# Final layer norm of the last tile: variance, square root and reciprocal folded into four partition quadrants, then spread back over all partitions by TensorE

A Trainium2 kernel in raw Bass, reviewed for correctness before it was run.

## The reference

~~~python
import jax
import jax.numpy as jnp
from jax import lax
import numpy as np
D_MODEL = 1024
BATCH = 1
SEQ = 2048
DEPTH = 1
DEC_BATCH = 1
DEC_SEQ = 32
PAST_LEN = 4096
CHUNK = 64
HEAD_DIM = 64
N_HEADS = 8
N_KV_HEADS = 2
GROUP = N_HEADS // N_KV_HEADS
ATTN_WIDTH = N_HEADS * HEAD_DIM
KV_WIDTH = N_KV_HEADS * HEAD_DIM
CONV_WIDTH = D_MODEL // 2
MIX_WIDTH = ATTN_WIDTH + CONV_WIDTH
IN_COLS = ATTN_WIDTH + 2 * KV_WIDTH + 2 * CONV_WIDTH
WINDOW = 128
WINDOW_CHUNKS = WINDOW // CHUNK
ROT_DIM = HEAD_DIM // 4
ROPE_THETA = 500000.0
ATTN_SCALE = HEAD_DIM ** -0.5
CONV_K = 31
FFN_CONV_K = 3
D_FF = 2816
PLE_DIM = 256
LN_EPS = 1e-5
DEEPNORM_ALPHA = (2.0 * DEPTH) ** 0.25
DEEPNORM_BETA = (8.0 * DEPTH) ** -0.25
kernel_name = 'hybrid_streaming_conformer_swa_step'
def _layer_norm(x, g, b):
    xf = x.astype(jnp.float32)
    mu = jnp.mean(xf, axis=-1, keepdims=True)
    var = jnp.mean(jnp.square(xf - mu), axis=-1, keepdims=True)
    y = (xf - mu) * lax.rsqrt(var + LN_EPS) * g.astype(jnp.float32) + b.astype(jnp.float32)
    return y.astype(x.dtype)
def _partial_rotary(x, pos):
    half = ROT_DIM // 2
    inv_freq = ROPE_THETA ** (-jnp.arange(half, dtype=jnp.float32) * (2.0 / ROT_DIM))
    ang = pos.astype(jnp.float32)[:, None] * inv_freq[None, :]
    cos = jnp.cos(ang)[None, :, None, :]
    sin = jnp.sin(ang)[None, :, None, :]
    xr = x[..., :ROT_DIM].astype(jnp.float32)
    x1, x2 = xr[..., :half], xr[..., half:]
    rot = jnp.concatenate([x1 * cos - x2 * sin, x2 * cos + x1 * sin], axis=-1).astype(x.dtype)
    return jnp.concatenate([rot, x[..., ROT_DIM:]], axis=-1)
def _causal_dwconv(x_ext, w, b):
    y = lax.conv_general_dilated(
        x_ext, w[:, None, :].astype(x_ext.dtype), window_strides=(1,), padding='VALID',
        dimension_numbers=('NWC', 'WIO', 'NWC'), feature_group_count=x_ext.shape[-1])
    return y + b.astype(y.dtype)
def _sink_softmax(scores, sinks):
    s = sinks.astype(jnp.float32).reshape(N_KV_HEADS, GROUP, 1, 1)
    m = jnp.maximum(jnp.max(scores, axis=-1, keepdims=True), s)
    p = jnp.exp(scores - m)
    return p / (jnp.sum(p, axis=-1, keepdims=True) + jnp.exp(s - m))
def _window_attn_prompt(q, k, v, sinks):
    b, s = q.shape[0], q.shape[1]
    n_chunks = s // CHUNK
    qc = q.reshape(b, n_chunks, CHUNK, N_KV_HEADS, GROUP, HEAD_DIM)
    kc = k.reshape(b, n_chunks, CHUNK, N_KV_HEADS, HEAD_DIM)
    vc = v.reshape(b, n_chunks, CHUNK, N_KV_HEADS, HEAD_DIM)
    def shift(t, n):
        if n == 0:
            return t
        return jnp.concatenate([jnp.zeros_like(t[:, :n]), t[:, :-n]], axis=1)
    shifts = range(WINDOW_CHUNKS - 1, -1, -1)
    k_band = jnp.concatenate([shift(kc, n) for n in shifts], axis=2)
    v_band = jnp.concatenate([shift(vc, n) for n in shifts], axis=2)
    band_shift = WINDOW_CHUNKS - 1 - jnp.arange(WINDOW) // CHUNK
    valid = jnp.arange(n_chunks)[:, None] >= band_shift[None, :]
    scores = jnp.einsum('bcqkgd,bcjkd->bckgqj', qc, k_band).astype(jnp.float32) * ATTN_SCALE
    scores = jnp.where(valid[None, :, None, None, None, :], scores, -jnp.inf)
    probs = _sink_softmax(scores, sinks).astype(v.dtype)
    out = jnp.einsum('bckgqj,bcjkd->bcqkgd', probs, v_band)
    return out.reshape(b, s, ATTN_WIDTH)
def _window_attn_sample(q, k_all, v_all, q_pos, k_pos, sinks):
    b, t = q.shape[0], q.shape[1]
    qg = q.reshape(b, t, N_KV_HEADS, GROUP, HEAD_DIM)
    q_chunk = q_pos // CHUNK
    k_chunk = k_pos // CHUNK
    valid = (k_chunk[None, :] <= q_chunk[:, None]) & (k_chunk[None, :] > q_chunk[:, None] - WINDOW_CHUNKS)
    scores = jnp.einsum('btkgd,bjkd->bkgtj', qg, k_all).astype(jnp.float32) * ATTN_SCALE
    scores = jnp.where(valid, scores, -jnp.inf)
    probs = _sink_softmax(scores, sinks).astype(v_all.dtype)
    out = jnp.einsum('bkgtj,bjkd->btkgd', probs, v_all)
    return out.reshape(b, t, ATTN_WIDTH)
def _layer(x, p, cache, w_in, attn_sinks, conv_dw_w, conv_dw_b, conv_ln_g, conv_ln_b, w_out,
           ln1_g, ln1_b, w_up, ffn_dw_w, ffn_dw_b, w_down, ln2_g, ln2_b, w_pe, w_pg, b_pg):
    b, t = x.shape[0], x.shape[1]
    proj = x @ w_in
    o1 = ATTN_WIDTH
    o2 = o1 + KV_WIDTH
    o3 = o2 + KV_WIDTH
    q = proj[..., :o1].reshape(b, t, N_HEADS, HEAD_DIM)
    k = proj[..., o1:o2].reshape(b, t, N_KV_HEADS, HEAD_DIM)
    v = proj[..., o2:o3].reshape(b, t, N_KV_HEADS, HEAD_DIM)
    u = proj[..., o3:]
    if cache is None:
        pos = jnp.arange(t, dtype=jnp.int32)
    else:
        pos = PAST_LEN + jnp.arange(t, dtype=jnp.int32)
    q = _partial_rotary(q, pos)
    k = _partial_rotary(k, pos)
    if cache is None:
        attn = _window_attn_prompt(q, k, v, attn_sinks)
        new_k = k[:, -WINDOW:]
        new_v = v[:, -WINDOW:]
        conv_prev = jnp.zeros((b, CONV_K - 1, CONV_WIDTH), x.dtype)
        ffn_prev = jnp.zeros((b, FFN_CONV_K - 1, 2 * D_FF), x.dtype)
    else:
        cache_k, cache_v, conv_prev, ffn_prev = cache
        n_cached = cache_k.shape[1]
        k_all = jnp.concatenate([cache_k, k], axis=1)
        v_all = jnp.concatenate([cache_v, v], axis=1)
        k_pos = jnp.concatenate([PAST_LEN - n_cached + jnp.arange(n_cached, dtype=jnp.int32), pos])
        attn = _window_attn_sample(q, k_all, v_all, pos, k_pos, attn_sinks)
        new_k = k_all[:, -WINDOW:]
        new_v = v_all[:, -WINDOW:]
    c_in = u[..., :CONV_WIDTH] * jax.nn.sigmoid(u[..., CONV_WIDTH:])
    c_ext = jnp.concatenate([conv_prev, c_in], axis=1)
    c = _causal_dwconv(c_ext, conv_dw_w, conv_dw_b)
    c = jax.nn.silu(_layer_norm(c, conv_ln_g, conv_ln_b))
    new_conv = c_ext[:, -(CONV_K - 1):]
    mix = jnp.concatenate([attn, c], axis=-1) @ w_out
    h = _layer_norm(DEEPNORM_ALPHA * x + mix, ln1_g, ln1_b)
    up = h @ w_up
    up_ext = jnp.concatenate([ffn_prev, up], axis=1)
    upc = _causal_dwconv(up_ext, ffn_dw_w, ffn_dw_b)
    f = (jax.nn.silu(upc[..., :D_FF]) * upc[..., D_FF:]) @ w_down
    new_ffn = up_ext[:, -(FFN_CONV_K - 1):]
    ple = jax.nn.sigmoid(h @ w_pg + b_pg) * (p @ w_pe)
    y = _layer_norm(DEEPNORM_ALPHA * h + f + ple, ln2_g, ln2_b)
    return y, (new_k, new_v, new_conv, new_ffn)
def setup_inputs(seed: int = 0) -> dict:
    key = jax.random.key(seed)
    ks = jax.random.split(key, 26)
    def nrm(k, shape, scale):
        return jax.random.normal(k, shape, jnp.float32) * scale
    return {
        'x_prompt': nrm(ks[0], (BATCH, SEQ, D_MODEL), 1.0),
        'x_sample': nrm(ks[1], (DEC_BATCH, DEC_SEQ, D_MODEL), 1.0),
        'p_prompt': nrm(ks[2], (DEPTH, BATCH, SEQ, PLE_DIM), 1.0),
        'p_sample': nrm(ks[3], (DEPTH, DEC_BATCH, DEC_SEQ, PLE_DIM), 1.0),
        'cache_attn_k': nrm(ks[4], (DEPTH, DEC_BATCH, WINDOW, N_KV_HEADS, HEAD_DIM), 1.0),
        'cache_attn_v': nrm(ks[5], (DEPTH, DEC_BATCH, WINDOW, N_KV_HEADS, HEAD_DIM), 1.0),
        'state_conv': nrm(ks[6], (DEPTH, DEC_BATCH, CONV_K - 1, CONV_WIDTH), 0.5),
        'state_ffn_conv': nrm(ks[7], (DEPTH, DEC_BATCH, FFN_CONV_K - 1, 2 * D_FF), 1.0),
        'w_in': nrm(ks[8], (DEPTH, D_MODEL, IN_COLS), D_MODEL ** -0.5),
        'attn_sinks': nrm(ks[9], (DEPTH, N_HEADS), 0.5),
        'conv_dw_w': nrm(ks[10], (DEPTH, CONV_K, CONV_WIDTH), CONV_K ** -0.5),
        'conv_dw_b': nrm(ks[11], (DEPTH, CONV_WIDTH), 0.02),
        'conv_ln_g': 1.0 + nrm(ks[12], (DEPTH, CONV_WIDTH), 0.02),
        'conv_ln_b': nrm(ks[13], (DEPTH, CONV_WIDTH), 0.02),
        'w_out': nrm(ks[14], (DEPTH, MIX_WIDTH, D_MODEL), MIX_WIDTH ** -0.5 * DEEPNORM_BETA),
        'ln1_g': 1.0 + nrm(ks[15], (DEPTH, D_MODEL), 0.02),
        'ln1_b': nrm(ks[16], (DEPTH, D_MODEL), 0.02),
        'w_up': nrm(ks[17], (DEPTH, D_MODEL, 2 * D_FF), D_MODEL ** -0.5),
        'ffn_dw_w': nrm(ks[18], (DEPTH, FFN_CONV_K, 2 * D_FF), FFN_CONV_K ** -0.5),
        'ffn_dw_b': nrm(ks[19], (DEPTH, 2 * D_FF), 0.02),
        'w_down': nrm(ks[20], (DEPTH, D_FF, D_MODEL), D_FF ** -0.5 * DEEPNORM_BETA),
        'ln2_g': 1.0 + nrm(ks[21], (DEPTH, D_MODEL), 0.02),
        'ln2_b': nrm(ks[22], (DEPTH, D_MODEL), 0.02),
        'w_pe': nrm(ks[23], (DEPTH, PLE_DIM, D_MODEL), PLE_DIM ** -0.5 * DEEPNORM_BETA),
        'w_pg': nrm(ks[24], (DEPTH, D_MODEL, D_MODEL), D_MODEL ** -0.5),
        'b_pg': nrm(ks[25], (DEPTH, D_MODEL), 0.02),
    }
def reference(x_prompt, x_sample, p_prompt, p_sample, cache_attn_k, cache_attn_v, state_conv,
              state_ffn_conv, w_in, attn_sinks, conv_dw_w, conv_dw_b, conv_ln_g, conv_ln_b, w_out,
              ln1_g, ln1_b, w_up, ffn_dw_w, ffn_dw_b, w_down, ln2_g, ln2_b, w_pe, w_pg, b_pg):
    h_p = x_prompt
    h_s = x_sample
    st_prompt = []
    st_sample = []
    for i in range(DEPTH):
        weights = (w_in[i], attn_sinks[i], conv_dw_w[i], conv_dw_b[i], conv_ln_g[i], conv_ln_b[i],
                   w_out[i], ln1_g[i], ln1_b[i], w_up[i], ffn_dw_w[i], ffn_dw_b[i], w_down[i],
                   ln2_g[i], ln2_b[i], w_pe[i], w_pg[i], b_pg[i])
        h_p, sp = _layer(h_p, p_prompt[i], None, *weights)
        h_s, ss = _layer(h_s, p_sample[i],
                         (cache_attn_k[i], cache_attn_v[i], state_conv[i], state_ffn_conv[i]),
                         *weights)
        st_prompt.append(sp)
        st_sample.append(ss)
    k_prompt = jnp.stack([s[0] for s in st_prompt])
    v_prompt = jnp.stack([s[1] for s in st_prompt])
    conv_prompt = jnp.stack([s[2] for s in st_prompt])
    ffn_prompt = jnp.stack([s[3] for s in st_prompt])
    k_sample = jnp.stack([s[0] for s in st_sample])
    v_sample = jnp.stack([s[1] for s in st_sample])
    conv_sample = jnp.stack([s[2] for s in st_sample])
    ffn_sample = jnp.stack([s[3] for s in st_sample])
    return (h_p, h_s, k_prompt, v_prompt, conv_prompt, ffn_prompt, k_sample, v_sample, conv_sample, ffn_sample)
_drawn_inputs = setup_inputs
def setup_inputs(seed=0):
    import zlib
    import numpy as np
    out = dict(_drawn_inputs(seed))
    spreads = {}
    factors = {'attn_sinks': 32.859,
     'conv_dw_b': 6.604,
     'conv_ln_g': 21.598,
     'conv_ln_b': 21.584,
     'ln1_g': 2.805,
     'ln1_b': 2.827,
     'ffn_dw_b': 7.32,
     'ln2_g': 7.561,
     'ln2_b': 7.76,
     'b_pg': 64.0}
    for name, (base, spread) in spreads.items():
        noise = np.random.default_rng([zlib.crc32(name.encode()), seed]).standard_normal(out[name].shape)
        drawn = base * np.exp(spread * noise) if base else spread * noise
        out[name] = jnp.asarray(drawn.astype(out[name].dtype))
    for name, factor in factors.items():
        out[name] = (out[name] * factor).astype(out[name].dtype)
    return out
~~~

## The kernel before

This version passed the check below.

Parts that the change does not touch are left out, as marked.

~~~python
import numpy as np
import concourse.bass as bass
from concourse import mybir
F32 = mybir.dt.float32
F32R = mybir.dt.float32r
ALU = mybir.AluOpType
ACT = mybir.ActivationFunctionType
AX = mybir.AxisListType
P = 128
D_MODEL, SEQ, DEC, PAST = 1024, 2048, 32, 4096
CHUNK, HD, N_HEADS, N_KV, WINDOW = 64, 64, 8, 2, 128
ROT, THETA = HD // 4, 500000.0
ATTN_W, KV_W, CONV_W = N_HEADS * HD, N_KV * HD, D_MODEL // 2
CONV_K, FFN_K, D_FF, PLE = 31, 3, 2816, 256
EPS, ALPHA, SCALE = 1e-5, 2.0 ** 0.25, HD ** -0.5
TOKENS = SEQ + DEC
KB = D_MODEL // P
HB = ATTN_W // P
FB = D_FF // P
PB = PLE // P
HALO, FHALO = CONV_K - 1, FFN_K - 1
NEG = -1e30
LENS = [384, 448, 448, 448, 320]
NT = len(LENS)
LAST = NT - 1
STARTS = [sum(LENS[:t]) for t in range(NT)]
GAP = LENS[LAST]
SMP = GAP + FHALO
WIDTH = LENS[:LAST] + [SMP + DEC]
WM = max(WIDTH)
COLS = SEQ + FHALO + DEC
K_CACHE = CHUNK + GAP
K_SMP = K_CACHE + CHUNK
K_COLS = max(CHUNK + WM, K_SMP + DEC)
G_STATE = HALO + GAP
G_SMP = G_STATE + HALO
G_END = G_SMP + DEC
G_COLS = HALO + WM
UNITS = [-(-n // P) for n in LENS[:LAST]] + [-(-LENS[LAST] // P) + 1]
# ... lines 40 to 44 left out
PARAM_COLS = _at
GLU = list(range(2 * HB))
KVQ = list(range(2 * HB, 2 * HB + 2 + HB))
IN_K, IN_V, IN_Q = 2 * HB, 2 * HB + 1, 2 * HB + 2
LATE = [IN_K] + list(range(IN_Q, IN_Q + HB))
N_IN = IN_Q + HB
PARTS = [list(range(0, 8)), list(range(8, 16)), list(range(16, FB))]
PANEL = {"in": 0, "out": N_IN, "pg": N_IN + KB, "u": N_IN + 2 * KB, "d": N_IN + 2 * KB + 2 * FB,
         "pe": N_IN + 2 * KB + 2 * FB + 3 * KB}
PANELS = PANEL["pe"] + KB
MAIN = ("in", "out", "u", "d", "pg", "pe")
MB, WS, RS, FS, XS = 5, 4, 3, 9, 2
CONV_BANK, AUX = 5, 6
X1_LOW_BEHIND, ATT_LOW_BEHIND = (6, 10), 2 * N_IN - 1 - len(LATE) + WS - 1
RUNNING = (("ln1", 0), ("ln1", LAST))
SPREAD = (("ln2", LAST - 1),)
def plan():
# ... lines 62 to 130 left out
    for i in range(NT):
# ... lines 132 to 155 left out
        if i == 0:
            one = {0: ("sqtree", 0), 1: ("var", "root", "scale", "affine", 1), 2: (2, "lo"), 3: (3,), 4: (4,)}
            for name in ("mean", "centre", "square"):
                stage(name, "ln1", 0)
        for n, g in enumerate(fill):
            stage(*g)
            for name in one.get(n, ()):
# ... lines 163 to 168 left out
            if 1 <= i < LAST and n in (3, 5):
                stage("x_split" if n == 3 else "x_low", i + 1)
        late = {0: [("mean",), ("centre",)], 1: [("square",)], 2: [("sqtree",)], 4: [("var",), ("root",), ("scale", 0, 1)],
                5: [("scale", 2, 3), ("affine", 0)], 6: [("affine", 1)], 8: [("affine", 2, 3)]}
        slots = [[("u", i, 2 * j), ("u", i, 2 * j + 1)] for j in range(9)]
        slots += [[("d", i, 0, 2 * k), ("d", i, 0, 2 * k + 1)] for k in range(4)]
# ... lines 175 to 180 left out
        split = None
        for k, two_groups in enumerate(slots):
            for g in two_groups:
                stage(*g)
# ... lines 185 to 204 left out
                    stage(name, "ln2", i - 1, *some)
    for m in range(KB):
        stage("d", LAST, 2, m)
        if 0 < m < KB - 1:
            stage("last_run", m)
    stage("last_mean")
    stage("tree", "ln2", LAST)
    stage("last_norm")
    return out
PLAN = plan()
ORDER = [e for e in PLAN if e[0] in MAIN]
NUM = {e: n for n, e in enumerate(ORDER)}
PIECED = (("cln", 0), ("ln2", LAST))
HALVES = 4
LN_NO = {e[1:]: n for n, e in enumerate([e for e in PLAN if e[0] == "tree"])}
LAST_NO = LN_NO["ln2", LAST]
LAST_ACT = 5
PIECES = [slice(k, k + 2) for k in range(0, KB, 2)]
GROUPS = len(ORDER)
assert len(NUM) == GROUPS == NT * PANELS
def cast_behind(n):
    return min(n + (WS - 1 if n < 6 else WS if n < 8 else WS + 1), GROUPS)
SUM_NO = {e: n for n, e in enumerate([e for e in LN_NO if e not in PIECED])}
assert LN_NO["cln", 0] == 0
def signals(n):
    return sum(HB if e == ("cln", 0) else len(pieces(*e)) for e in list(LN_NO)[:n])
def ready_before(t):
    return sum(len(pieces("ln1", i)) for i in range(t))
def pieces(name, t):
    return PIECES if (name, t) in RUNNING + SPREAD else [slice(0, HB if name == "cln" else KB)]
END = signals(LAST_NO)
def panel_of(e):
    return PANEL[e[0]] + (e[2] * KB + e[3] if e[0] == "d" else e[2])
def blocks_in(e):
    return len(PARTS[e[2]]) if e[0] == "d" else PB if e[0] == "pe" else KB
def f_slot(t, j):
    return (t * (FB + PB) + j) % FS
def unit_no(t, u):
    return sum(UNITS[:t]) + u
class Chain:
    def __init__(self, eng, sem):
        self.eng, self.sem, self.n = eng, sem, 0
    def step(self, ins):
        ins.then_inc(self.sem, 1)
        self.n += 1
    def wait(self):
        self.eng.wait_ge(self.sem, self.n)
def build(nc, I, O):
    sem = nc.alloc_semaphore
    at = [-(-nc.sbuf_base // 32) * 32]
    def place(name, cols, dt=F32, offset=None):
# ... lines 256 to 290 left out
    sq_base = at[0]
    sq = place("sq", [KB, WM])
    prob = place("prob", [N_HEADS, P], offset=sq_base)
    prob_t = place("prob_t", [N_HEADS, P], offset=sq_base + N_HEADS * P * 4)
    v_tok = place("v_tok", [8, P], offset=sq_base + 2 * N_HEADS * P * 4)
    small_base = sq_base + (2 * N_HEADS + 8) * P * 4
    smx, smax, snm, ssk, ssum, sesk, sden, sinv = (
        place(name, [N_HEADS], offset=small_base + 32 * n)
        for n, name in enumerate(("smx", "smax", "snm", "ssk", "ssum", "sesk", "sden", "sinv")))
    assert (2 * N_HEADS + 8) * P + 8 * N_HEADS <= KB * WM
    par = place("par", [PARAM_COLS])
    u_state = place("u_state", [2 * FB, FHALO])
    u_last = place("u_last", [2, 2 * FB, FHALO])
    ident = place("ident", [P])
    mean8 = place("mean8", [P])
    mean4 = place("mean4", [P])
    u_prev = place("u_prev", [2, 2 * FB, FHALO])
    zero = place("zero", [HB, FHALO])
    eps = place("eps", [1])
    spare = place("spare", [1])
    assert at[0] <= nc.sbuf_usable_end, (at[0], nc.sbuf_usable_end)
    ps = nc.alloc_psum_tensor("ps", [P, 8, 512], F32)
    def prm(name, k=0):
        return par[:, PARAMS[name] + k:PARAMS[name] + k + 1]
    pe_main = sem("pe_main")
    raw_in = [sem(f"raw_in{k}") for k in range(RS)]
    w_hi_done, w_lo_done = sem("w_hi_done"), sem("w_lo_done")
    first_hi, first_lo = sem("first_hi"), sem("first_lo")
    const_in, const_set, zero_set, state_in, cache_in = (
        sem(n) for n in ("const_in", "const_set", "zero_set", "state_in", "cache_in"))
    x_in = [sem("x_in0"), sem("x_in1")]
    x1_in = [sem("x1_in0"), sem("x1_in1")]
    x_hi, x_lo, x1_lo, att0_lo = sem("x_hi"), sem("x_lo"), sem("x1_lo"), sem("att0_lo")
    table_in = sem("table_in")
    xres_in = [sem(f"xres_in{k}") for k in range(XS)]
    p_in, p_hi, p_lo = sem("p_in"), sem("p_hi"), sem("p_lo")
    gate_done, glu_done, qk_done, v_done = (sem(n) for n in ("gate_done", "glu_done", "qk_done", "v_done"))
    conv_in, conv_read, conv_done, halo_done = sem("conv_in"), sem("conv_read"), sem("conv_done"), sem("halo_done")
    z_done, down_done, sig_done, ple_done, ple_added = (
        sem(n) for n in ("z_done", "down_done", "sig_done", "ple_done", "ple_added"))
    tap0_done, taps_done, silu_done, prod_done, f_hi_done, f_lo_done, kept_done = (
        sem(n) for n in ("tap0_done", "taps_done", "silu_done", "prod_done", "f_hi_done", "f_lo_done", "kept_done"))
    sum_done, mean_done, centred, sq_done, sqsum_done, var_done, std_done, scaled, affine_done = (
        sem(n) for n in ("sum_done", "mean_done", "centred", "sq_done", "sqsum_done", "var_done", "std_done", "scaled",
                         "affine_done"))
    hi_done, h_ready, mix_lo, att_hi, att_lo = (
        sem(n) for n in ("hi_done", "h_ready", "mix_lo", "att_hi", "att_lo"))
    vt_done, vtok_done, mask_set, s_done, neg_max, exp_done, prob_done, turn_done, probt_done, o_done, att_done = (
        sem(n) for n in ("vt_done", "vtok_done", "mask_set", "s_done", "neg_max", "exp_done", "prob_done", "turn_done",
                         "probt_done", "o_done", "att_done"))
    end_act, end_dve = sem("end_act"), sem("end_dve")
    last_summed, last_paired = sem("last_summed"), sem("last_paired")
    cln_weighted, cln_sigmoid_done = sem("cln_weighted"), sem("cln_sigmoid_done")
    dve_step, act_step = sem("dve_step"), sem("act_step")
    y_out, rows_out, cache_out = sem("y_out"), sem("rows_out"), sem("cache_out")
    CONSTS = 3
    low = [e[1:] for e in PLAN if e[0] == "lo"]
    hi_no = {e: sum(HB if f == ("cln", 0) else len(pieces(*f)) for f in low[:n]) for n, e in enumerate(low)}
    def bank(e):
        return NUM[e] % MB
    def computed(eng, e):
        eng.wait_ge(pe_main, NUM[e] + 1)
    def last_in(t):
        return max((e for e in ORDER if e[0:2] == ("in", t)), key=NUM.get)
    def taken(eng, e):
        kind, t, k = e[0:3]
        if kind == "in" and k < IN_K:
            eng.wait_ge(glu_done if k % 2 else gate_done, t * HB + k // 2 + 1)
        elif kind == "in" and k == IN_V:
            eng.wait_ge(v_done, t + 1)
        elif kind == "in":
# ... lines 362 to 379 left out
    def unit(t, u):
        smp = t == LAST and u == UNITS[t] - 1
        return (DEC, CHUNK + DEC, True) if smp else (min(P, LENS[t] - u * P), P, False)
    def ln_of(name, t):
        w = WIDTH[t]
# ... lines 385 to 389 left out
    with nc.Block() as block:
        @block.sync
        def _(sp):
            def load_behind(n):
# ... lines 394 to 408 left out
                if n == 2 * N_IN:
                    sp.dma_start(O["ks"][:, 0:WINDOW - DEC], I["kc"][:, DEC:]).then_inc(cache_out, 16)
                    sp.dma_start(O["vs"][:, 0:WINDOW - DEC], I["vc"][:, DEC:]).then_inc(cache_out, 16)
            for n, e in enumerate(ORDER):
                if n >= RS:
                    sp.wait_ge(w_lo_done, n - RS + 1)
# ... lines 415 to 433 left out
            for half in range(2):
                b = slice(HB * half, HB * half + HB)
                sp.wait_ge(end_act, LAST_ACT if half else HB)
                if half:
                    sp.wait_ge(end_dve, KB - LAST_ACT)
                for tok, c, cnt in prompt_and_sample(LAST, STARTS[LAST], SEQ)[:1 if half else 2]:
                    sp.dma_start(y[:, b, c:c + cnt], res[:, b, tok:tok + cnt]).then_inc(y_out, 16)
            sp.wait_ge(rows_out, 7 * 16)
            sp.wait_ge(cache_out, 2 * 16)
            sp.wait_ge(y_out, 16 * (NT + 3))
        @block.gpsimd
        def _(pool):
            pool.memset(zero[:], 0.0).then_inc(zero_set, 1)
            pool.memset(k_ext[:, 0, 0:CHUNK], 0.0)
            pool.memset(v_ext[:, 0, 0:CHUNK], 0.0)
            pool.memset(g_in[:, :, 0:HALO], 0.0)
            pool.memset(mean8[:], 1.0 / D_MODEL)
            pool.memset(mean4[:], 1.0 / CONV_W)
            pool.memset(eps[:], EPS).then_inc(const_set, 1)
            for n, e in enumerate(ORDER):
                w = blocks_in(e) * P
                pool.wait_ge(w_hi_done if n else first_hi, n + 1)
                for half, c in enumerate((slice(0, w // 2), slice(w // 2, w))):
                    if n == 0 and half:
                        pool.wait_ge(w_hi_done, 1)
                    ins = pool.tensor_tensor(w_lo[:, n % WS, c], w_raw[:, n % RS, c], w_hi[:, n % WS, c].bitcast(F32),
                                             ALU.subtract)
                    if n == 0 and half == 0:
                        ins.then_inc(first_lo, 1)
                ins.then_inc(w_lo_done, 1)
                for half, panel in enumerate(X1_LOW_BEHIND):
                    if n == panel:
                        pool.wait_ge(x_hi, 3 + half)
                        for b in range(HB * half, HB * half + HB):
                            pool.tensor_tensor(f_lo[:, b, 0:WIDTH[1]], x1_raw[:, b, 0:WIDTH[1]],
                                               f_hi[:, b, 0:WIDTH[1]].bitcast(F32), ALU.subtract).then_inc(x1_lo, 1)
                if n == ATT_LOW_BEHIND:
                    pool.wait_ge(att_hi, 1)
                    for b in range(HB):
                        pool.tensor_tensor(a_lo[0][:, b, 0:WIDTH[0]], a_raw[0][:, b, 0:WIDTH[0]],
                                           a_hi[:, b, 0:WIDTH[0]].bitcast(F32), ALU.subtract).then_inc(att0_lo, 1)
        @block.tensor
        def _(pe):
# ... lines 477 to 519 left out
            def group(e):
# ... lines 521 to 529 left out
                for k in range(done, len(xs)):
# ... lines 531 to 537 left out
                    mm = multiply(n, k, xs[k], out, k == 0, k == len(xs) - 1)
                mm.then_inc(pe_main, 1)
            def values_by_token(t):
                pe.wait_ge(v_done, t + 1)
# ... lines 542 to 549 left out
                for n, (c, keys) in enumerate(windows(t)):
                    mm = pe.transpose(ps[0:keys, AUX + n // 4, n % 4 * P:n % 4 * P + P], v_ext[:, t % 2, c:c + keys], ident[:])
                mm.then_inc(vt_done, 1)
            def scores(t, u):
                rows, keys, smp = unit(t, u)
# ... lines 555 to 562 left out
                for h in range(HB):
                    for kv in range(N_KV):
                        r = slice(HD * kv, HD * kv + HD)
                        if smp:
                            mm = pe.matmul(ps[0:DEC, AUX + kv, h * P:h * P + keys], q[r, h, SMP:SMP + DEC],
                                           k_ext[r, t % 2, K_CACHE:K_CACHE + keys], start=True, stop=True)
                            continue
                        for ab in range(rows // CHUNK):
                            none = CHUNK if first and ab == 0 else 0
                            c = u * P + ab * CHUNK
                            mm = pe.matmul(ps[CHUNK * ab:CHUNK * ab + CHUNK, AUX + kv, h * P + none:(h + 1) * P],
                                           q[r, h, c:c + CHUNK], k_ext[r, t % 2, c + none:c + P],
                                           start=True, stop=True)
                mm.then_inc(s_done, 1)
            def turn(t, u):
                rows, keys, smp = unit(t, u)
                pe.wait_ge(prob_done, unit_no(t, u) + 1)
                for h in range(N_HEADS):
                    mm = pe.transpose(ps[0:keys, AUX + h // HB, h % HB * P:h % HB * P + rows], prob[0:rows, h, 0:keys],
                                      ident[0:rows, 0:rows])
                mm.then_inc(turn_done, 1)
            def mixed(t, u):
                rows, keys, smp = unit(t, u)
                n = min(rows, CHUNK)
                window = LENS[t] // CHUNK if smp else 2 * u
                pe.wait_ge(probt_done, unit_no(t, u) + 1)
                for kv in range(N_KV):
                    for ab in range(rows // n):
                        mm = pe.matmul(ps[HD * kv:HD * kv + HD, AUX, ab * HB * CHUNK:ab * HB * CHUNK + HB * n],
                                       v_tok[0:keys, window + ab, HD * kv:HD * kv + HD],
                                       prob_t[0:keys, HB * kv:HB * kv + HB, CHUNK * ab:CHUNK * ab + n],
                                       start=True, stop=True)
                mm.then_inc(o_done, 1)
            def mean(name, t, done, arrived, b):
                ones = mean4 if name == "cln" else mean8
                pe.wait_ge(arrived, SUM_NO[name, t] + 1)
                pe.matmul(ps[:, b, 0:WIDTH[t]], ones[:], sq[:, 0, 0:WIDTH[t]], start=True, stop=True).then_inc(done, 1)
            def first_mean(lo, hi):
                w = WIDTH[0]
# ... lines 602 to 604 left out
                for c in range(lo, hi):
                    mm = pe.matmul(ps[:, AUX, 0:w], mean4[:], a_raw[1][:, c, 0:w], start=c == 0, stop=c == HB - 1)
                if hi == HB:
                    mm.then_inc(mean_done, 1)
            def first_variance():
                w = WIDTH[0]
                for c in range(HB):
                    pe.wait_ge(sq_done, c + 1)
                    mm = pe.matmul(ps[:, AUX + 1, 0:w], mean4[:], sq[:, c, 0:w], start=c == 0, stop=c == HB - 1)
                mm.then_inc(var_done, 1)
            def last_mean():
                w = WIDTH[LAST]
                pe.wait_ge(scaled, END)
                pe.wait_ge(last_summed, 1)
                pe.matmul(ps[:, AUX, 0:w], mean8[:], sq[:, 0, 0:w], start=True, stop=False)
                pe.wait_ge(down_done, (LAST * 3 + 3) * KB)
                pe.matmul(ps[:, AUX, 0:w], mean8[:], res[:, KB - 1, 0:w], start=False, stop=True).then_inc(mean_done, 1)
            def last_variance():
                w = WIDTH[LAST]
                for n in range(len(PIECES)):
                    if n == 0:
                        pe.wait_ge(sq_done, END + 1)
                    else:
                        pe.wait_ge(last_paired, n)
                    for k in ((0, 1) if n == 0 else (2 * n,)):
                        mm = pe.matmul(ps[:, AUX + 1, 0:w], mean8[:], sq[:, k, 0:w], start=k == 0, stop=k == KB - 2)
                mm.then_inc(var_done, 1)
            for e in PLAN:
                if e[0] in MAIN:
                    group(e)
                elif e[0] == "out_half":
                    out_half(e[1])
                elif e[0] == "first_mean":
                    first_mean(*e[1:])
                elif e[0] == "first_norm":
                    first_variance()
                elif e[0] == "last_mean":
                    last_mean()
                elif e[0] == "last_norm":
                    last_variance()
                elif e[0] == "vt":
                    values_by_token(e[1])
                elif e[0] == "scores":
                    scores(*e[1:])
                elif e[0] == "turn":
                    turn(*e[1:])
# ... lines 651 to 657 left out
        def _(act):
# ... lines 659 to 735 left out
            def first_tap(e):
# ... lines 737 to 747 left out
                if t == LAST:
                    act.copy(u_last[:, 0, b, :], src[:, GAP:GAP + FHALO])
                    act.copy(u_last[:, 1, b, :], src[:, w:w + FHALO]).then_inc(kept_done, 1)
                    steps.step(act.copy(src[:, FHALO + GAP:FHALO + SMP], u_state[:, b, :]))
                    steps.wait()
                if n >= 2:
                    act.wait_ge(f_lo_done if half else prod_done, n - 1)
# ... lines 755 to 758 left out
                act.activation(u_out[:, n % 2, half, 0:w], src[:, FHALO:FHALO + w], ACT.Identity, bias=par[:, blk + 3:blk + 4],
                               scale=par[:, blk + 2:blk + 3]).then_inc(tap0_done, 1)
            def silu(t, j):
                n = t * FB + j
# ... lines 763 to 839 left out
            def squares(name, t):
                z, hi, lo, nb, w = ln_of(name, t)
                for n, b in enumerate(pieces(name, t)):
                    act.wait_ge(centred, signals(LN_NO[name, t]) + n + 1)
                    act.activation(sq[:, b, 0:w], z[:, b, :], ACT.Square).then_inc(sq_done, 1)
            def load_functions(func):
                steps.wait()
                steps.step(act.activation(spare[:, 0:1], eps[:, 0:1], func))
            def root(name, t):
                n, w = LN_NO[name, t], WIDTH[t]
                if (name, t) == ("ln1", 0):
                    load_functions(ACT.Sqrt)
                act.wait_ge(var_done, n + 1)
                act.activation(ps[:, AUX + 1, 0:w], ps[:, AUX + 1, 0:w], ACT.Sqrt, bias=eps[:, 0:1]).then_inc(std_done, 1)
            def high(name, t):
                z, hi, lo, nb, w = ln_of(name, t)
                act.wait_ge(affine_done, signals(LN_NO[name, t]) + 1)
                act.copy(hi, z).then_inc(hi_done, 1)
            def cln_sigmoid(t):
                z, hi, lo, nb, w = ln_of("cln", t)
                act.wait_ge(cln_weighted, t)
                act.activation(sq[:, 0:HB, 0:w], z, ACT.Sigmoid).then_inc(cln_sigmoid_done, 1)
            def affine(name, t, *some):
                z, hi, lo, nb, w = ln_of(name, t)
# ... lines 864 to 868 left out
                for n in some or range(len(parts)):
                    b = parts[n]
                    act.wait_ge(scaled, before + n + 1)
                    for k in range(b.start, b.stop):
                        r = z[:, k, :]
                        ins = act.activation(r, r, func, bias=prm(name + "_b", k), scale=prm(name + "_g", k))
                    ins.then_inc(affine_done, 1)
                    if (name, t) in RUNNING:
# ... lines 877 to 883 left out
            def first_norm():
                w = WIDTH[0]
                for c in range(HB):
                    act.wait_ge(centred, c + 1)
                    act.activation(sq[:, c, 0:w], a_raw[1][:, c, 0:w], ACT.Square).then_inc(sq_done, 1)
                load_functions(ACT.Sqrt)
                act.wait_ge(var_done, 1)
                act.activation(ps[:, AUX + 1, 0:w], ps[:, AUX + 1, 0:w], ACT.Sqrt, bias=eps[:, 0:1]).then_inc(std_done, 1)
                load_functions(ACT.Silu)
                for c in range(HB):
                    r = a_raw[1][:, c, 0:w]
                    act.wait_ge(scaled, c + 1)
                    act.activation(r, r, ACT.Silu, bias=prm("cln_b", c), scale=prm("cln_g", c)).then_inc(affine_done, 1)
                    act.wait_ge(affine_done, c + 1)
                    act.copy(a_hi[:, HB + c, 0:w], r).then_inc(hi_done, 1)
            def last_norm():
                w = WIDTH[LAST]
                for n, b in enumerate(PIECES):
                    act.wait_ge(centred, END + n + 1)
                    act.activation(sq[:, b, 0:w], res[:, b, 0:w], ACT.Square).then_inc(sq_done, 1)
                load_functions(ACT.Sqrt)
                act.wait_ge(var_done, LAST_NO + 1)
                act.activation(ps[:, AUX + 1, 0:w], ps[:, AUX + 1, 0:w], ACT.Sqrt, bias=eps[:, 0:1]).then_inc(std_done, 1)
                load_functions(ACT.Identity)
                for k in range(LAST_ACT):
                    r = res[:, k, 0:w]
                    act.wait_ge(scaled, END + k // 2 + 1)
                    act.activation(r, r, ACT.Identity, bias=prm("ln2_b", k), scale=prm("ln2_g", k)).then_inc(end_act, 1)
                act.wait_ge(end_act, LAST_ACT)
                act.wait_ge(end_dve, KB - LAST_ACT)
                y = O["yT"].rearrange("(b p) t -> p b t", p=P)
                act.dma_start(y[:, HB:KB, SEQ:SEQ + DEC], res[:, HB:KB, SMP:SMP + DEC]).then_inc(y_out, 16)
            load_x(0)
            act.wait_ge(const_set, 1)
            steps.step(act.activation(spare[:, 0:1], eps[:, 0:1], ACT.Sigmoid))
            w = HB * P
            act.wait_ge(raw_in[0], 16)
            act.copy(w_hi[:, 0, 0:w], w_raw[:, 0, 0:w]).then_inc(first_hi, 1)
            split_x(0, 0)
            act.copy(w_hi[:, 0, w:2 * w], w_raw[:, 0, w:2 * w]).then_inc(w_hi_done, 1)
            split_x(0, 1)
# ... lines 925 to 988 left out
        def _(dve):
# ... lines 990 to 999 left out
            def take_in(e, now=False):
# ... lines 1001 to 1012 left out
                elif k >= IN_K and k != IN_V and (t != 1 or now):
# ... lines 1014 to 1024 left out
                    own.step(dve.stream_shuffle(tmp, src[:, 0:w], SHUFFLE))
                    own.wait()
                    own.step(dve.tensor_tensor(src[:, 0:w], src[:, 0:w], cos[:, 0:w], ALU.mult))
                    own.step(dve.tensor_tensor(tmp, tmp, sin[:, 0:w], ALU.mult))
                    own.wait()
                    for tok, cnt, dst in parts:
                        ins = dve.tensor_tensor(dst, src[:, tok:tok + cnt], tmp[:, tok:tok + cnt], ALU.add)
# ... lines 1032 to 1039 left out
            def later_taps(e):
# ... lines 1041 to 1044 left out
                own.step(dve.scalar_tensor_tensor(dst, src[:, 1:1 + w], par[:, blk + 1:blk + 2], dst, ALU.mult, ALU.add))
                own.wait()
                dve.scalar_tensor_tensor(dst, src[:, 0:w], par[:, blk:blk + 1], dst, ALU.mult, ALU.add
                                         ).then_inc(taps_done, 1)
# ... lines 1049 to 1065 left out
            def take_down(e):
# ... lines 1067 to 1075 left out
                else:
                    if m == 0:
                        own.wait()
                    dve.tensor_tensor(r, r, ps[:, bank(e), 0:w], ALU.add).then_inc(down_done, 1)
            def add_low(t):
# ... lines 1081 to 1122 left out
            def convolved(t, c):
                even, odd = (res[:, 2 * c, :], res[:, 2 * c + 1, :]) if t == 0 else (acc[:, 0, :], acc[:, 1, :])
                own.wait()
                dve.wait_ge(conv_read, t * HB + c + 1)
                if c == 0:
# ... lines 1128 to 1136 left out
            def maxima(t, u):
# ... lines 1138 to 1143 left out
                own.step(dve.tensor_reduce(smx[0:rows, :], src, AX.X, ALU.max))
                own.wait()
                sk = par[0:rows, PARAMS["sinks"]:PARAMS["sinks"] + N_HEADS]
                own.step(dve.scalar_tensor_tensor(smax[0:rows, :], smx[0:rows, :], SCALE, sk, ALU.mult, ALU.max))
                own.wait()
                dve.tensor_scalar(snm[0:rows], smax[0:rows, :], -1.0, None, ALU.mult)
                dve.tensor_tensor(ssk[0:rows], sk, smax[0:rows, :], ALU.subtract).then_inc(neg_max, 1)
            def divide(t, u):
                rows, keys, smp = unit(t, u)
                dve.wait_ge(exp_done, unit_no(t, u) + 1)
                own.step(dve.tensor_tensor(sden[0:rows, :], ssum[0:rows], sesk[0:rows], ALU.add))
                own.wait()
                own.step(dve.reciprocal(sinv[0:rows, :], sden[0:rows, :]))
                own.wait()
                pr = prob[0:rows, :, 0:keys]
                dve.tensor_tensor(pr, pr, sinv[0:rows, :].unsqueeze(2).broadcast_to([rows, N_HEADS, keys]), ALU.mult
# ... lines 1160 to 1165 left out
            def tree(src, nb, w, done):
                while nb > 1:
# ... lines 1168 to 1170 left out
                    if nb > 1:
                        own.step(ins)
                        own.wait()
                ins.then_inc(done, 1)
            def sums(name, t):
# ... lines 1176 to 1181 left out
                if name == "cln":
                    dve.wait_ge(att_done, unit_no(t, UNITS[t]))
                    own.wait()
                elif name == "ln1":
                    dve.wait_ge(z_done, (t + 1) * KB)
# ... lines 1187 to 1195 left out
            def running_sum(t, m):
# ... lines 1197 to 1201 left out
                if m > 1:
                    own.wait()
                ins = dve.tensor_tensor(total, h_raw[:, 0, c] if m == 1 else total, h_raw[:, m, c], ALU.add)
                if m == KB - 1:
# ... lines 1206 to 1208 left out
            def last_run(m):
# ... lines 1210 to 1213 left out
                else:
                    own.wait()
                ins = dve.tensor_tensor(total, res[:, 0, 0:WIDTH[LAST]] if m == 1 else total, res[:, m, 0:WIDTH[LAST]], ALU.add)
                if m == KB - 2:
# ... lines 1218 to 1220 left out
            def square_sums(name, t):
# ... lines 1222 to 1228 left out
                for n in range(1, len(parts)):
                    dve.wait_ge(sq_done, signals(LN_NO[name, t]) + n + 1)
                    own.step(dve.tensor_tensor(both, both, sq[:, parts[n], 0:w], ALU.add))
                    own.wait()
                dve.tensor_tensor(sq[:, 0, 0:w], sq[:, 0, 0:w], sq[:, 1, 0:w], ALU.add).then_inc(sqsum_done, 1)
            def scale(name, t, *some):
                z, hi, lo, nb, w = ln_of(name, t)
                std = ps[:, AUX + 1, 0:w]
                parts = pieces(name, t)
                if not some or some[0] == 0:
                    if name != "cln":
                        dve.wait_ge(std_done, LN_NO[name, t] + 1)
                        own.step(dve.reciprocal(std, std))
                    own.wait()
                    dve.wait_ge(centred, signals(LN_NO[name, t]) + len(parts))
                for n in some or range(len(parts)):
                    b = parts[n]
                    dve.tensor_tensor(z[:, b, :], z[:, b, :], std.unsqueeze(1).broadcast_to([P, b.stop - b.start, w]), ALU.mult
                                      ).then_inc(scaled, 1)
            def cln_inverse(t):
                std = ps[:, AUX + 1, 0:WIDTH[t]]
                dve.wait_ge(std_done, LN_NO["cln", t] + 1)
                own.step(dve.reciprocal(std, std))
            def cln_affine(t):
                z, hi, lo, nb, w = ln_of("cln", t)
# ... lines 1254 to 1257 left out
            def cln_product(t):
                z, hi, lo, nb, w = ln_of("cln", t)
                dve.wait_ge(cln_sigmoid_done, t)
                dve.wait_ge(cln_weighted, t)
                dve.tensor_tensor(z, z, sq[:, 0:HB, 0:w], ALU.mult).then_inc(affine_done, 1)
            def rest(name, t):
                z, hi, lo, nb, w = ln_of(name, t)
                for n, b in enumerate(pieces(name, t)):
                    dve.wait_ge(hi_done, hi_no[name, t] + n + 1)
                    dve.tensor_tensor(lo[:, b, :], z[:, b, :], hi[:, b, :].bitcast(F32), ALU.subtract
                                      ).then_inc(mix_lo if name == "cln" else h_ready, 1)
            def first_norm():
                w = WIDTH[0]
                dve.wait_ge(mean_done, 1)
                for c in range(HB):
                    z = a_raw[1][:, c, 0:w]
                    dve.tensor_tensor(z, z, ps[:, AUX, 0:w], ALU.subtract).then_inc(centred, 1)
                dve.wait_ge(std_done, 1)
                std = ps[:, AUX + 1, 0:w]
                own.step(dve.reciprocal(std, std))
                own.wait()
                dve.wait_ge(centred, HB)
                for c in range(HB):
                    z = a_raw[1][:, c, 0:w]
                    dve.tensor_tensor(z, z, std, ALU.mult).then_inc(scaled, 1)
                for c in range(HB):
                    dve.wait_ge(hi_done, c + 1)
                    dve.tensor_tensor(a_lo[1][:, c, 0:w], a_raw[1][:, c, 0:w], a_hi[:, HB + c, 0:w].bitcast(F32), ALU.subtract
                                      ).then_inc(mix_lo, 1)
            def last_norm():
                w = WIDTH[LAST]
                dve.wait_ge(mean_done, LAST_NO + 1)
                for b in PIECES:
                    z = res[:, b, 0:w]
                    dve.tensor_tensor(z, z, ps[:, AUX, 0:w].unsqueeze(1).broadcast_to([P, 2, w]), ALU.subtract
                                      ).then_inc(centred, 1)
                for n in range(1, len(PIECES)):
                    dve.wait_ge(sq_done, END + n + 1)
                    dve.tensor_tensor(sq[:, 2 * n, 0:w], sq[:, 2 * n, 0:w], sq[:, 2 * n + 1, 0:w], ALU.add
                                      ).then_inc(last_paired, 1)
                dve.wait_ge(std_done, LAST_NO + 1)
                std = ps[:, AUX + 1, 0:w]
                own.step(dve.reciprocal(std, std))
                own.wait()
                dve.wait_ge(centred, END + len(PIECES))
                for b in PIECES:
                    z = res[:, b, 0:w]
                    dve.tensor_tensor(z, z, std.unsqueeze(1).broadcast_to([P, 2, w]), ALU.mult).then_inc(scaled, 1)
                dve.wait_ge(scaled, END + len(PIECES))
                for k in range(LAST_ACT, KB):
                    r = res[:, k, 0:w]
                    dve.tensor_scalar(r, r, prm("ln2_g", k), prm("ln2_b", k), ALU.mult, ALU.add).then_inc(end_dve, 1)
            split_x(0)
            dve.wait_ge(const_in, 16 * CONSTS)
            for e in PLAN:
                what = e[0]
                if what == "in":
                    take_in(e)
                elif what == "rope":
                    take_in(("in", *e[1:]), True)
                elif what == "out":
                    take_out(e)
                elif what == "u":
                    later_taps(e)
# ... lines 1322 to 1358 left out
                elif what == "sqtree":
                    square_sums(*e[1:])
                elif what == "scale":
                    scale(*e[1:])
                elif what == "cln_inverse":
                    cln_inverse(e[2])
# ... lines 1365 to 1374 left out
SHUFFLE = [p + ROT // 2 if p < ROT // 2 else p - ROT // 2 if p < ROT else p for p in range(32)]
UP_ORDER = [b for j in range(FB) for b in (j, FB + j)]
# ... lines 1377 to 1412 left out
def kernel(**inputs):
# ... lines 1414 to 1437 left out
    ins = {k: nc.dram_tensor(f"in_{k}", v.shape, mybir.dt.from_np(v.dtype), kind="ExternalInput").ap() for k, v in arrays.items()}
    outs = {k: nc.dram_tensor(f"out_{k}", v, F32, kind="ExternalOutput").ap() for k, v in shapes.items()}
# ... lines 1440 to 1450 left out
~~~

## The change

The tail of the kernel runs a square root and a reciprocal over 354 columns that are identical on all 128 partitions. The change has TensorE write each quarter of the columns into its own 32-partition quadrant, so that ScalarE and VectorE process only 89 columns. Four one-row matmuls then broadcast the inverse deviation to every partition in bank `AUX`. The 1/1024 held in `mean8` is cancelled by scaling the variance and epsilon by 1/1024² before the root.

~~~diff
--- before.py
+++ after.py
@@ -219,8 +219,11 @@
 LN_NO = {e[1:]: n for n, e in enumerate([e for e in PLAN if e[0] == "tree"])}
 LAST_NO = LN_NO["ln2", LAST]
 LAST_ACT = 5
 PIECES = [slice(k, k + 2) for k in range(0, KB, 2)]
+ROWS = 32
+QUARTER = -(-WIDTH[LAST] // (P // ROWS))
+QUARTERS = [min(g * QUARTER, WIDTH[LAST] - QUARTER) for g in range(P // ROWS)]
 GROUPS = len(ORDER)
 assert len(NUM) == GROUPS == NT * PANELS
 def cast_behind(n):
     return min(n + (WS - 1 if n < 6 else WS if n < 8 else WS + 1), GROUPS)
@@ -306,8 +309,9 @@
     mean4 = place("mean4", [P])
     u_prev = place("u_prev", [2, 2 * FB, FHALO])
     zero = place("zero", [HB, FHALO])
     eps = place("eps", [1])
+    eps_low = place("eps_low", [1])
     spare = place("spare", [1])
     assert at[0] <= nc.sbuf_usable_end, (at[0], nc.sbuf_usable_end)
     ps = nc.alloc_psum_tensor("ps", [P, 8, 512], F32)
     def prm(name, k=0):
@@ -339,8 +343,9 @@
         sem(n) for n in ("vt_done", "vtok_done", "mask_set", "s_done", "neg_max", "exp_done", "prob_done", "turn_done",
                          "probt_done", "o_done", "att_done"))
     end_act, end_dve = sem("end_act"), sem("end_dve")
     last_summed, last_paired = sem("last_summed"), sem("last_paired")
+    last_inverse, last_spread = sem("last_inverse"), sem("last_spread")
     cln_weighted, cln_sigmoid_done = sem("cln_weighted"), sem("cln_sigmoid_done")
     dve_step, act_step = sem("dve_step"), sem("act_step")
     y_out, rows_out, cache_out = sem("y_out"), sem("rows_out"), sem("cache_out")
     CONSTS = 3
@@ -448,8 +453,9 @@
             pool.memset(v_ext[:, 0, 0:CHUNK], 0.0)
             pool.memset(g_in[:, :, 0:HALO], 0.0)
             pool.memset(mean8[:], 1.0 / D_MODEL)
             pool.memset(mean4[:], 1.0 / CONV_W)
+            pool.memset(eps_low[:], EPS / D_MODEL ** 2)
             pool.memset(eps[:], EPS).then_inc(const_set, 1)
             for n, e in enumerate(ORDER):
                 w = blocks_in(e) * P
                 pool.wait_ge(w_hi_done if n else first_hi, n + 1)
@@ -619,17 +625,23 @@
                 pe.matmul(ps[:, AUX, 0:w], mean8[:], sq[:, 0, 0:w], start=True, stop=False)
                 pe.wait_ge(down_done, (LAST * 3 + 3) * KB)
                 pe.matmul(ps[:, AUX, 0:w], mean8[:], res[:, KB - 1, 0:w], start=False, stop=True).then_inc(mean_done, 1)
             def last_variance():
-                w = WIDTH[LAST]
                 for n in range(len(PIECES)):
                     if n == 0:
                         pe.wait_ge(sq_done, END + 1)
                     else:
                         pe.wait_ge(last_paired, n)
                     for k in ((0, 1) if n == 0 else (2 * n,)):
-                        mm = pe.matmul(ps[:, AUX + 1, 0:w], mean8[:], sq[:, k, 0:w], start=k == 0, stop=k == KB - 2)
+                        for g, c in enumerate(QUARTERS):
+                            mm = pe.matmul(ps[ROWS * g:ROWS * g + ROWS, AUX + 1, 0:QUARTER], mean8[:, 0:ROWS],
+                                           sq[:, k, c:c + QUARTER], start=k == 0, stop=k == KB - 2)
                 mm.then_inc(var_done, 1)
+                pe.wait_ge(last_inverse, 1)
+                for g, c in enumerate(QUARTERS):
+                    mm = pe.matmul(ps[:, AUX, c:c + QUARTER], mean8[ROWS * g:ROWS * g + 1, :],
+                                   sq[ROWS * g:ROWS * g + 1, 1, 0:QUARTER], start=True, stop=True)
+                mm.then_inc(last_spread, 1)
             for e in PLAN:
                 if e[0] in MAIN:
                     group(e)
                 elif e[0] == "out_half":
@@ -902,9 +914,10 @@
                     act.wait_ge(centred, END + n + 1)
                     act.activation(sq[:, b, 0:w], res[:, b, 0:w], ACT.Square).then_inc(sq_done, 1)
                 load_functions(ACT.Sqrt)
                 act.wait_ge(var_done, LAST_NO + 1)
-                act.activation(ps[:, AUX + 1, 0:w], ps[:, AUX + 1, 0:w], ACT.Sqrt, bias=eps[:, 0:1]).then_inc(std_done, 1)
+                act.activation(ps[:, AUX + 1, 0:QUARTER], ps[:, AUX + 1, 0:QUARTER], ACT.Sqrt, bias=eps_low[:, 0:1],
+                               scale=1.0 / D_MODEL ** 2).then_inc(std_done, 1)
                 load_functions(ACT.Identity)
                 for k in range(LAST_ACT):
                     r = res[:, k, 0:w]
                     act.wait_ge(scaled, END + k // 2 + 1)
@@ -1295,12 +1308,12 @@
                     dve.wait_ge(sq_done, END + n + 1)
                     dve.tensor_tensor(sq[:, 2 * n, 0:w], sq[:, 2 * n, 0:w], sq[:, 2 * n + 1, 0:w], ALU.add
                                       ).then_inc(last_paired, 1)
                 dve.wait_ge(std_done, LAST_NO + 1)
-                std = ps[:, AUX + 1, 0:w]
-                own.step(dve.reciprocal(std, std))
-                own.wait()
+                dve.reciprocal(sq[:, 1, 0:QUARTER], ps[:, AUX + 1, 0:QUARTER]).then_inc(last_inverse, 1)
                 dve.wait_ge(centred, END + len(PIECES))
+                dve.wait_ge(last_spread, 1)
+                std = ps[:, AUX, 0:w]
                 for b in PIECES:
                     z = res[:, b, 0:w]
                     dve.tensor_tensor(z, z, std.unsqueeze(1).broadcast_to([P, 2, w]), ALU.mult).then_inc(scaled, 1)
                 dve.wait_ge(scaled, END + len(PIECES))
~~~

## The check

The check is the build for the chip, then a run in the instruction-level simulator with its race detector on. The run must end, and the outputs must be finite and agree with the reference within bounds. The ways it can end:

A. it passes
B. a data race: two accesses to the same memory (SBUF, PSUM or DRAM) that nothing orders, a PSUM bank conflict among them
C. a semaphore race: a wait that different increments can meet, or an increment or clear that is not ordered with a wait and can change what the wait sees
D. deadlock or hang: instructions wait on each other for ever, whether the build finds the cycle, the simulator stops, or the run times out
E. NaN or inf turns up in an output or on the way
F. wrong values: finite, but they differ from the reference by more than the check allows
G. a read of memory that was never written or still holds another tile's data, or an access out of bounds
H. the build refuses the kernel: no space, an operand or instruction that the hardware rules do not allow, or a check of the builder such as low-precision accumulation
I. the chip stops the program with an error

## The review, before the run

**Shapes.** `WIDTH[LAST]` is 320 + 2 + 32 = 354. `QUARTER` is 89 and `QUARTERS` is [0, 89, 178, 265]. The slices cover 0..353. Columns 265 and 266 are computed twice with equal values, and the later write has `start=True`, so nothing is added. Each variance matmul has M=32 at output partition 32g, so ScalarE reads 128 written partitions by 89 written columns. No unwritten PSUM is read.

**Accumulation.** Four groups are open at once in bank `AUX + 1`, interleaved as k = 0, 1, 2, 4, 6, with `start=k == 0`. The Trainium skill (PSUM) says that `start` clears the bank only on the quadrants written, and that groups in different quadrants are independent. Each group owns exactly one quadrant, so g=1's start does not erase g=0's sum.

**Numerics.** The root gives sqrt((var + eps)/1024²) = std/1024. The reciprocal is 1024/std, and the K=1 matmul with 1/1024 returns 1/std. `eps_low` is about 9.5e-12, a normal fp32 value. Powers of two add no error.

**`sq[:, 1]` is reused for the inverse.** ACT wrote it, and PE read it at k=1. The reciprocal waits for `std_done`, which follows `var_done` from the last PE matmul, so the PE read is finished. DVE pairs only blocks 2..7, so it has no read of block 1 in flight. The new PE read waits on `last_inverse`.

**Bank `AUX` is reused for the spread.** DVE reads the mean there while centring. PE passes `last_paired` 3, which needs `sq_done` END+4, which needs `centred` END+4. All four centring reads are therefore complete before the spread. DVE waits on `last_spread` before reading `std`. The reciprocal reads `AUX + 1`, not the bank being written.

**Counts and cycles.** `last_inverse` and `last_spread` each get one increment and one wait for 1. The chain PE → ACT → DVE → PE → DVE has no cycle, since the pair additions precede the reciprocal. Dropping one `own.step` also drops its count in `Chain`. DVE still waits `centred` before rereading `res`.

**Constants and space.** `eps_low` is set before the `eps` memset that carries `const_set`, and ACT waits on that. It takes one more small slot. The placement assertion depends on lines left out, so a small risk of running out of space remains.

**Operand rules.** The column tiles start at 0/32/64/96, as do the K=1 row operands. These are legal tile positions, and each start agrees between `mean8` and `sq`. The multiply has only one PSUM input.

**Least trusted place.** The spread matmuls take operands at `mean8[ROWS * g:ROWS * g + 1, :]`, so they sit in four different row tiles, yet all write all four quadrants of bank `AUX` with no wait between them. The skill's PSUM page says that different row tiles may not write one bank and quadrant at the same time, and that silicon raises a collision at four or more fp32 columns; here there are 89.

The older `scores` code, with row tiles at 0 and 64, keeps them in separate banks through `AUX + kv`, so it sets no precedent. On hardware this is a genuine hazard.

Whether the check sees it depends on whether the simulator's detector treats matmuls of one engine in different row tiles as concurrent. If it goes by engine program order, as the unsignalled matmul sequences elsewhere suggest, it sees four ordered writes and correct data. The visible code does not settle that. Every cross-engine order is closed, so passing is somewhat more likely, with the bank conflict a strong second.

Chances: A 0.51, B 0.31, C 0.01, D 0.01, E 0.01, F 0.04, G 0.02, H 0.06, I 0.03.

Forecast: A

## The result

The version failed with a data race.

~~~text
PsumBankConflict: PSUM bank conflict (core 0): PE WRITE(ps) and the earlier PE WRITE(ps) both use PSUM bank 6, partitions 0-31, and nothing orders them: the earlier instruction is PE instruction #12332 and engine PE is only synchronized with PE instructions through #12331. PSUM collision: two Tensor Engine matmuls from different row tiles (stationary operands at SBUF partitions 0 and 32, tiling mode 32x128) write the same PSUM bank quadrant (partitions 0-127 and 0-127) without ordering. The PE array runs different row tiles of one tiling mode concurrently; on trn2 this is NRT error 1004 (PSUM_COLLISION) at 4 or more fp32 columns per matmul and silently wrong sums at 1-2 columns. Order the two with a semaphore wait, or put them on different banks. (neuron-cc's scheduler fences such pairs, in a pass concourse does not run; Tile serializes the accesses to each PSUM bank.)
Prior Instruction I-16441 :  PE Matmult wait:S[last_inverse]>=1 out=[dt.float32@ps_set+3072:[[4096, 128], [1, 89]]] in=[dt.float32@sq_75_set+448:[[3584, 1], [1, 89]], dt.float32@mean8_91_set:[[128, 1], [1, 128]]] start_tensor_calc=True stop_tensor_calc=True tile_size=(32, 128) tile_position=(0, 0) 
Current Instruction I-16442 :  PE Matmult out=[dt.float32@ps_set+3161:[[4096, 128], [1, 89]]] in=[dt.float32@sq_75_set+115136:[[3584, 1], [1, 89]], dt.float32@mean8_91_set+4096:[[128, 1], [1, 128]]] start_tensor_calc=True stop_tensor_calc=True tile_size=(32, 128) tile_position=(32, 0) 
~~~

## The repair

A later version passed the same check. Against the failing version:

~~~diff
--- before.py
+++ after.py
@@ -216,19 +216,20 @@
 NUM = {e: n for n, e in enumerate(ORDER)}
 PIECED = (("cln", 0), ("ln2", LAST))
 HALVES = 4
 LN_NO = {e[1:]: n for n, e in enumerate([e for e in PLAN if e[0] == "tree"])}
 LAST_NO = LN_NO["ln2", LAST]
 LAST_ACT = 5
 PIECES = [slice(k, k + 2) for k in range(0, KB, 2)]
 ROWS = 32
 QUARTER = -(-WIDTH[LAST] // (P // ROWS))
-QUARTERS = [min(g * QUARTER, WIDTH[LAST] - QUARTER) for g in range(P // ROWS)]
+QUARTERS = [g * QUARTER for g in range(P // ROWS)]
+assert QUARTER * len(QUARTERS) <= WM
 GROUPS = len(ORDER)
 assert len(NUM) == GROUPS == NT * PANELS
 def cast_behind(n):
     return min(n + (WS - 1 if n < 6 else WS if n < 8 else WS + 1), GROUPS)
 SUM_NO = {e: n for n, e in enumerate([e for e in LN_NO if e not in PIECED])}
 assert LN_NO["cln", 0] == 0
 def signals(n):
     return sum(HB if e == ("cln", 0) else len(pieces(*e)) for e in list(LN_NO)[:n])
 def ready_before(t):
@@ -631,20 +632,20 @@
                         pe.wait_ge(sq_done, END + 1)
                     else:
                         pe.wait_ge(last_paired, n)
                     for k in ((0, 1) if n == 0 else (2 * n,)):
                         for g, c in enumerate(QUARTERS):
                             mm = pe.matmul(ps[ROWS * g:ROWS * g + ROWS, AUX + 1, 0:QUARTER], mean8[:, 0:ROWS],
                                            sq[:, k, c:c + QUARTER], start=k == 0, stop=k == KB - 2)
                 mm.then_inc(var_done, 1)
                 pe.wait_ge(last_inverse, 1)
-                for g, c in enumerate(QUARTERS):
-                    mm = pe.matmul(ps[:, AUX, c:c + QUARTER], mean8[ROWS * g:ROWS * g + 1, :],
+                for g in range(len(QUARTERS)):
+                    mm = pe.matmul(ps[:, g, 0:QUARTER], mean8[ROWS * g:ROWS * g + 1, :],
                                    sq[ROWS * g:ROWS * g + 1, 1, 0:QUARTER], start=True, stop=True)
                 mm.then_inc(last_spread, 1)
             for e in PLAN:
                 if e[0] in MAIN:
                     group(e)
                 elif e[0] == "out_half":
                     out_half(e[1])
                 elif e[0] == "first_mean":
                     first_mean(*e[1:])
@@ -1306,22 +1307,23 @@
                                       ).then_inc(centred, 1)
                 for n in range(1, len(PIECES)):
                     dve.wait_ge(sq_done, END + n + 1)
                     dve.tensor_tensor(sq[:, 2 * n, 0:w], sq[:, 2 * n, 0:w], sq[:, 2 * n + 1, 0:w], ALU.add
                                       ).then_inc(last_paired, 1)
                 dve.wait_ge(std_done, LAST_NO + 1)
                 dve.reciprocal(sq[:, 1, 0:QUARTER], ps[:, AUX + 1, 0:QUARTER]).then_inc(last_inverse, 1)
                 dve.wait_ge(centred, END + len(PIECES))
                 dve.wait_ge(last_spread, 1)
-                std = ps[:, AUX, 0:w]
+                parts = len(QUARTERS)
+                std = ps[:, 0:parts, 0:QUARTER].unsqueeze(1).broadcast_to([P, 2, parts, QUARTER])
                 for b in PIECES:
-                    z = res[:, b, 0:w]
-                    dve.tensor_tensor(z, z, std.unsqueeze(1).broadcast_to([P, 2, w]), ALU.mult).then_inc(scaled, 1)
+                    z = res[:, b, 0:parts * QUARTER].rearrange("p b (g c) -> p b g c", g=parts)
+                    dve.tensor_tensor(z, z, std, ALU.mult).then_inc(scaled, 1)
                 dve.wait_ge(scaled, END + len(PIECES))
                 for k in range(LAST_ACT, KB):
                     r = res[:, k, 0:w]
                     dve.tensor_scalar(r, r, prm("ln2_g", k), prm("ln2_b", k), ALU.mult, ALU.add).then_inc(end_dve, 1)
             split_x(0)
             dve.wait_ge(const_in, 16 * CONSTS)
             for e in PLAN:
                 what = e[0]
                 if what == "in":
~~~

## Which parts matter

Each of these was run through the same check:

- only the part of the repair at lines 225 to 225 (from `QUARTERS = [min(g * QUARTER, WIDTH[LAST] - QUARTER) for g in range(P /`) of the failing version: failed with a data race, as before
- only the part of the repair at lines 640 to 641 (from `for g, c in enumerate(QUARTERS):`) of the failing version: gave wrong values ("output 0 (1, 2048, 1024): relative error 5.201e-01 (under 2e-2 is asked for); farthest at (0, 1857, 521): 36.251953125 for -30.103290557861328 / output 1 (1, 32, 1024): relative error 1.299e+00 (under 2e-2 is asked for); farthest at (0, 2, 243): 19.32655143737793 for -35.5512809753418 / output 2 (1, 1, 128, 2, 64): relative error 4.299e-07 (under 2e-2 is asked for); farthest at (0, 0, 96, 1, 11): -0.46358752250671387 for -0.4635850191116333")
- only the part of the repair at lines 1315 to 1318 (from `std = ps[:, AUX, 0:w]`) of the failing version: failed with a data race, as before
- the repair without its part at lines 225 to 225 (from `QUARTERS = [min(g * QUARTER, WIDTH[LAST] - QUARTER) for g in range(P /`) of the failing version: gave wrong values ("output 0 (1, 2048, 1024): relative error 7.015e-03 (under 2e-2 is asked for); farthest at (0, 2007, 71): -28.60441017150879 for -25.915620803833008 / output 1 (1, 32, 1024): relative error 7.338e-02 (under 2e-2 is asked for); farthest at (0, 2, 243): -42.39334487915039 for -35.5512809753418 / output 2 (1, 1, 128, 2, 64): relative error 4.299e-07 (under 2e-2 is asked for); farthest at (0, 0, 96, 1, 11): -0.46358752250671387 for -0.4635850191116333")
- the repair without its part at lines 640 to 641 (from `for g, c in enumerate(QUARTERS):`) of the failing version: failed with a data race, as before
- the repair without its part at lines 1315 to 1318 (from `std = ps[:, AUX, 0:w]`) of the failing version: gave wrong values ("output 0 (1, 2048, 1024): relative error 5.201e-01 (under 2e-2 is asked for); farthest at (0, 1857, 521): 36.251953125 for -30.103290557861328 / output 1 (1, 32, 1024): relative error 1.299e+00 (under 2e-2 is asked for); farthest at (0, 2, 243): 19.32655143737793 for -35.5512809753418 / output 2 (1, 1, 128, 2, 64): relative error 4.299e-07 (under 2e-2 is asked for); farthest at (0, 0, 96, 1, 11): -0.46358752250671387 for -0.4635850191116333")

## Why

The fault is the spread loop at the end of `last_variance`:

`for g, c in enumerate(QUARTERS):`
`mm = pe.matmul(ps[:, AUX, c:c + QUARTER], mean8[ROWS * g:ROWS * g + 1, :],`

The stationary operand is one row at partition `ROWS * g`, so the four matmuls use row tiles 0, 32, 64 and 96. Each writes all 128 partitions of the same bank, `AUX` = 6. Only the first is preceded by a wait, `pe.wait_ge(last_inverse, 1)`, and nothing stands between them.

The message matches trips g=0 and g=1. The outputs start at element 3072 = 6·512 and at 3161 = 3072 + 89. The tile positions are (0, 0) and (32, 0), both of size (32, 128). PE is known to be synchronized only through #12331, while the earlier write is #12332. According to the tool, the array runs different row tiles of one mode concurrently, so issue order does not order the two writes. Disjoint columns do not help, because the conflict is over the bank and quadrant. The run stopped at this pair. The later trips have the same form, but no message about them is shown.

The variance loop above it is different. Its operand `mean8[:, 0:ROWS]` spans all 128 rows, and the four outputs lie in separate quadrants.

The part at lines 640 to 641 removes the race by writing `ps[:, g, 0:QUARTER]`, one bank per row tile. Applied alone, it turns the race into wrong values; with everything else applied but not this, the race remains. It is a cure, not a silencer: the concurrent row tiles no longer share a bank. Banks 0 to 3 are free by then. They are among the `MB` = 5 main banks, the last eight groups are `d` groups, and `last_mean` waits for `down_done` at `(LAST * 3 + 3) * KB` earlier in PE order.

The other two parts do not touch the race, but the cure needs them for correct values:

- Lines 1315 to 1318 move the reader to the four banks. Without them VectorE still multiplies by bank `AUX`, which then still holds the mean. Output 0 is off by 5.201e-01 and output 1 by 1.299e+00.
- Line 225 makes the last quarter start at 267 instead of 265. The new reader views the columns as four contiguous runs of 89, so run 3 covers 267 to 355. With 265 kept, those columns are scaled by the inverse of the column two to the left. Of the columns that hold tokens, prompt columns 267 to 319 and all the sample columns, from `SMP` = 322, are affected. This fits output 0 at 7.015e-03, under the bound, and output 1 at 7.338e-02, over it. The farthest prompt point, token 2007, is column 279, because `STARTS[LAST]` is 1728.

The runs 4·89 = 356 exceed the width 354 by two columns. The runs fit in `WM` = 448, which the new assertion checks, and the two extra columns are not stored.

The evidence does not show whether the failing version's numbers were otherwise right. Nor does it show whether semaphore waits between the four matmuls, with bank `AUX` kept, would pass (not run).

## On a chip

Yes, it would do harm. The Trainium skill's PSUM page reports that two TensorE writes from different row tiles of one tiling mode into one bank and quadrant raise error 1004 at four or more fp32 columns per matmul, and each of these has 89. The tool's message says the same; no chip run of this kernel is shown.

## The review in hindsight

The review found the exact place. It named the four row tiles at `mean8[ROWS * g:ROWS * g + 1, :]`, the shared bank `AUX`, the missing waits, the rule against it and the 89 columns. It still forecast A and gave B 0.31.

The step that went wrong is: "If it goes by engine program order, as the unsignalled matmul sequences elsewhere suggest, it sees four ordered writes and correct data." That took the older unsignalled sequences as a sign that the detector accepts program order for row tiles, and they show nothing of the sort. In the visible code `mean`, `first_mean`, `first_variance` and `last_mean` contract over all 128 partitions, and the transposes in `turn` start at partition 0. The one visible case with row tiles at 0 and 64, `scores`, separates them with `AUX + kv`.

So none of these visible sequences writes one bank from two row tiles. The review had itself said that `scores` "sets no precedent", then leaned on precedent anyway. Since the check lists a PSUM bank conflict among its races, a documented collision that no code line closed should have decided for B.

The quadrant accumulation, the reuse of `sq[:, 1]`, the cross-engine waits and the scaling by 1/1024² are kept in the version that passed; the failing run stopped at the race and does not test them all.

## What to carry to other kernels

When a change adds matmuls with a short contraction, write down each one's row tile (start partition of the stationary operand), bank and output quadrants. Matmuls in different row tiles of one tiling mode that write one bank and quadrant are not ordered by program order, even at disjoint columns; give each its own bank, as here, after checking that the bank is free by then, or order them with a semaphore wait, as the tool message advises.
When the outputs move to separate banks, check that the reader's column grouping matches the writer's offsets. Here an overlapping last quarter, which the offsets `c` put in the right columns of one shared bank, left the last run's inverse off by two columns once the four runs were read as contiguous, as the run without line 225 showed.
